# A change to a kernel

A Trainium2 kernel in raw Bass for eight cores. Each change is traced through the code before it is run; then its result is given, and at the end why.

## The inputs

From the reference program:

~~~python
D_MODEL = 1024
BATCH = 16
SEQ = 256
DEPTH = 4
DEC_BATCH = 4
DEC_SEQ = 1024
PAST_LEN = 256
GRID_W = 64
N_MIXERS = 2
N_DIFF_LAYERS = (DEPTH + 1) // 2
N_NA_LAYERS = DEPTH // 2
DIFF_DK = 64
DIFF_DV = 2 * DIFF_DK
DIFF_HEADS = D_MODEL // (2 * DIFF_DK)
NA_DH = 64
NA_HEADS = D_MODEL // NA_DH
NA_KH_MAX = 8
NA_KW = 16
NA_QB_W = 16
NA_KB_W = NA_QB_W + NA_KW
D_FF = 4 * D_MODEL
ROPE_BASE = 10000.0
EPS = 1e-6
NEG_INF = -1e30
def setup_inputs(seed: int = 0) -> dict:
    key = jax.random.key(seed)
    ks = jax.random.split(key, 40)
    def nrm(k, shape, scale=1.0):
        return jax.random.normal(k, shape, jnp.float32) * scale
    D = D_MODEL
    return {
        "x_prompt": nrm(ks[0], (BATCH, SEQ, D)),
        "x_sample": nrm(ks[1], (DEC_BATCH, DEC_SEQ, D)),
        "cache_diff_k": nrm(ks[2], (DEC_BATCH, N_DIFF_LAYERS, PAST_LEN, DIFF_HEADS, 2 * DIFF_DK)),
        "cache_diff_v": nrm(ks[3], (DEC_BATCH, N_DIFF_LAYERS, PAST_LEN, DIFF_HEADS, DIFF_DV)),
        "cache_na_k": nrm(ks[4], (DEC_BATCH, N_NA_LAYERS, PAST_LEN, NA_HEADS, NA_DH)),
        "cache_na_v": nrm(ks[5], (DEC_BATCH, N_NA_LAYERS, PAST_LEN, NA_HEADS, NA_DH)),
        "c": nrm(ks[6], (DEC_BATCH, D)),
        "c_ctx": nrm(ks[7], (D,)),
        "w_ada": nrm(ks[8], (DEPTH, D, 6 * D), 0.5 * D ** -0.5),
        "b_ada": nrm(ks[9], (DEPTH, 6 * D), 0.01),
        "norm_mix_g": 1.0 + nrm(ks[10], (DEPTH, D), 0.02),
        "norm_mlp_g": 1.0 + nrm(ks[11], (DEPTH, D), 0.02),
        "w_fc1": nrm(ks[12], (DEPTH, D, D_FF), D ** -0.5),
        "w_fc2": nrm(ks[13], (DEPTH, D_FF, D), D_FF ** -0.5),
        "w_qkv_diff": nrm(ks[14], (N_DIFF_LAYERS, D, 3 * D), D ** -0.5),
        "w_o_diff": nrm(ks[15], (N_DIFF_LAYERS, DIFF_HEADS * DIFF_DV, D), (DIFF_HEADS * DIFF_DV) ** -0.5),
        "q_norm_diff_g": 1.0 + nrm(ks[16], (N_DIFF_LAYERS, DIFF_DK), 0.02),
        "k_norm_diff_g": 1.0 + nrm(ks[17], (N_DIFF_LAYERS, DIFF_DK), 0.02),
        "lambda_q1": nrm(ks[18], (N_DIFF_LAYERS, DIFF_DK), 0.1),
        "lambda_k1": nrm(ks[19], (N_DIFF_LAYERS, DIFF_DK), 0.1),
        "lambda_q2": nrm(ks[20], (N_DIFF_LAYERS, DIFF_DK), 0.1),
        "lambda_k2": nrm(ks[21], (N_DIFF_LAYERS, DIFF_DK), 0.1),
        "subln_g": 1.0 + nrm(ks[22], (N_DIFF_LAYERS, DIFF_DV), 0.02),
        "w_qkv_na": nrm(ks[23], (N_NA_LAYERS, D, 3 * D), D ** -0.5),
        "w_o_na": nrm(ks[24], (N_NA_LAYERS, NA_HEADS * NA_DH, D), (NA_HEADS * NA_DH) ** -0.5),
        "q_norm_na_g": 1.0 + nrm(ks[25], (N_NA_LAYERS, NA_DH), 0.02),
        "k_norm_na_g": 1.0 + nrm(ks[26], (N_NA_LAYERS, NA_DH), 0.02),
        "rel_bias_na": nrm(ks[27], (N_NA_LAYERS, NA_HEADS, 2 * NA_KH_MAX - 1, 2 * NA_KW - 1), 0.1),
    }
~~~

## The kernel

This version passes the check below. Parts that the changes do not touch are left out, as marked.

~~~python
import math
from contextlib import ExitStack
import numpy as np
import concourse.bass as bass
import concourse.mybir as mybir
from concourse.bass_utils import run_bass_kernel_spmd
F32 = mybir.dt.float32
BF16 = mybir.dt.bfloat16
AF = mybir.ActivationFunctionType
ALU = mybir.AluOpType
AX = mybir.AxisListType
D = 1024
NT = 1024
DEPTH = 4
L_CTX = 256
EPS = 1e-6
MASKED = -30000.0
N_CORES = 8
NS = 4
def is_na(l):
    return l % 2 == 1
def spread(groups, extra):
    out = []
    for i, g in enumerate(groups):
        out += g + extra.get(i, [])
    return out
def late_norm(l, w, start):
    got = {start: [("nsq", l, w, 7, 1), ("nrs", l, w, 1)]}
    for i in range(4):
        got[start + 1 + i] = [("nap", l, w, 2 * i, 1), ("nap", l, w, 2 * i + 1, 1)]
    return got
def proj_order(l):
    groups, back = [], []
# ... lines 34 to 56 left out
    extra = late_norm(l, 0, 0) if l > 0 else {0: [("nrs", l, 0, 1)], **{
        1 + i: [("nap", l, 0, 2 * i, 1), ("nap", l, 0, 2 * i + 1, 1)] for i in range(4)}}
    if is_na(l):
        extra[43] = [("vex", l)]
        tail.append(("vxm", l))
    return [("ones", l)] + spread(groups, extra) + tail
def diff_order(l):
    ada = [("ada", 0, s) for s in range(4, 12)] + [("ada", 1, s) for s in range(4)] if l == 0 else \
        [("ada", l + 1, s) for s in range(12)]
    tiles = [(u, kb) for u in range(16) for kb in range(10)]
    out = [("ds", l) + tiles[0], ("ds", l) + tiles[1]]
    for n, (u, kb) in enumerate(tiles):
        if n + 2 < len(tiles):
            out.append(("ds", l) + tiles[n + 2])
        out.append(("dv", l, u, kb))
        if kb == 1 and u < len(ada):
            out.append(ada[u])
        if u > 0 and kb in (1, 3, 6):
            out.append(("de", l, u - 1, {1: 1, 3: 2, 6: 3}[kb]))
        if kb == 9:
            out.append(("de", l, u, 0))
    return out, [[("de", l, 15, 1)], [("de", l, 15, 2)], [("de", l, 15, 3)]]
def na_order(l):
# ... lines 80 to 86 left out
    for n, it in enumerate(stream):
        if n + 3 < len(stream):
            out.append(stream[n + 3])
        if it[0] == "ns":
            out.append(("nv",) + it[1:])
            if it[3] == 4:
                out.append(("ne", l, it[2]))
                if it[2] + 4 < 16:
                    out.append(("bt", l, it[2] + 4))
    return [("bt", l, 2), ("bt", l, 3)] + out, [[("nt", l, 15)]]
def o_order(l, late):
    groups = [[("o", l, m, hf)] for hf in range(2) for m in range(8)]
    extra = {}
    for i, items in enumerate(late):
        extra[i] = list(items)
    for n in range(16):
        m, hf = n % 8, n // 8
        if (m, hf) != (7, 1):
            extra[n + 2 if n < 14 else 15] = extra.get(n + 2 if n < 14 else 15, []) + [("nsq", l, 1, m, hf)]
    extra[9] = extra[9] + [("nrs", l, 1, 0)]
    for i in range(4):
        extra[10 + i] = extra[10 + i] + [("nap", l, 1, 2 * i, 0), ("nap", l, 1, 2 * i + 1, 0)]
    return [("modd", l, 1)] + spread(groups, extra)
F2_ORDER = [(m, hf) for m in range(6) for hf in range(2)] + [(6, 0), (7, 0), (6, 1), (7, 1)]
def mlp_order(l):
    pairs = [(s, hf) for s in (0, 1) for hf in (0,)] + [(s, 1) for s in (0, 1)]
    pairs += [(s, hf) for s in range(2, 8) for hf in range(2)]
    groups = [[("f1", l, 4 * s + m4, hf)] for s, hf in pairs for m4 in range(4)]
    extra = late_norm(l, 1, 0)
    ada = {0: [("ada", 1, s) for s in range(4, 12)], 1: [("ada", 2, s) for s in range(12)]}.get(l, [])
    cut = len(ada) // 2
    for i, it in enumerate(ada[:cut]):
        extra[20 + 7 * i] = [it]
    out = spread(groups, extra)
    late_modd = [("modd", l + 1, 0)] if l + 1 < DEPTH else []
    if l + 1 < DEPTH and is_na(l + 1):
        out += [("bt", l + 1, u) for u in range(2)]
    elif l + 1 < DEPTH:
        out.append(("tab", l + 1))
    for g, (m, hf) in enumerate(F2_ORDER):
        for q in range(4):
            out.append(("f2", l, m, hf, q))
            if l + 1 < DEPTH and q == 1 and g > 0:
                pm, phf = F2_ORDER[g - 1]
                out.append(("nsq", l + 1, 0, pm, phf))
                if (pm, phf) == (7, 0):
                    out += late_modd
                    out.append(("nrs", l + 1, 0, 0))
                    out += [("nap", l + 1, 0, c, 0) for c in range(8)]
            if l + 1 == DEPTH and q == 3:
                out.append(("y", m, hf))
        if g % 2 == 1 and cut + g // 2 < len(ada):
            out.append(ada[cut + g // 2])
    return out
def whole_order():
    out = [("ada", 0, s) for s in range(4)]
    out += [("nsq", 0, 0, c, hf) for hf in range(2) for c in range(8)]
    out += [("modd", 0, 0), ("nrs", 0, 0, 0)] + [("nap", 0, 0, c, 0) for c in range(8)] + [("tab", 0)]
    for l in range(DEPTH):
        out += proj_order(l)
        att, late = na_order(l) if is_na(l) else diff_order(l)
        out += att + o_order(l, late) + mlp_order(l)
    return with_loads(out)
def slab_key(it):
    kind = it[0]
# ... lines 152 to 165 left out
    first, last = {}, {}
    for n, it in enumerate(order):
# ... lines 168 to 174 left out
    for n, it in enumerate(order):
# ... lines 176 to 181 left out
NA_PARTS = {
# ... lines 183 to 188 left out
def build_program():
    nc = bass.Bass("TRN2", target_bir_lowering=False)
    order = whole_order()
    seen, nth, at = {}, {}, {}
    for n, it in enumerate(order):
        nth[it] = seen.get(it[0], 0)
        seen[it[0]] = nth[it] + 1
        at[it] = n
    last_use = {}
    for it in order:
# ... lines 199 to 201 left out
    for n, it in enumerate(order):
# ... lines 203 to 217 left out
    stream_na = {}
    for l in (1, 3):
        for it in order:
            if it[0] in ("ns", "nt") and it[1] == l:
                stream_na[it] = sum(1 for k in stream_na if k[1] == l)
    na_slot = {(it[1], n): it for it, n in stream_na.items()}
    def count(kind, it):
        return sum(1 for k in order[:at[it]] if k[0] == kind)
    kth = {}
    for it in order:
        if it[0] == "qf" and it[2] == 1:
            kth[it[1:]] = len(kth)
    def f2_n(l, m, hf):
        return 16 * l + F2_ORDER.index((m, hf))
    def diff_nth(it):
        return nth[it] - 32 * (it[1] // 2)
    ada_before = {it: count("ada", it) for it in order if it[0] in ("modd", "qk", "qn", "v", "de")}
    ot_before = {it: sum(1 for k in order[:at[it]] if k[0] == "de" and k[3] == 3) for it in order if it[0] == "ada"}
    CONST_SP, CONST_POOL = 16 * 8, 16 * 5
    def din(name, shape):
        return nc.dram_tensor(name, list(shape), F32, kind="ExternalInput").ap()
    def dout(name, shape):
        return nc.dram_tensor(name, list(shape), F32, kind="ExternalOutput").ap()
# ... lines 241 to 263 left out
    bias_d = din("bias", (2, 16, 128, 2048))
    y_d = dout("y", (128, 8, NT))
    nk_d = dout("nk", (DEPTH, 8, 128, NT))
    nv_d = dout("nv", (DEPTH, NT, D))
    es = ExitStack()
    with es:
        def sb(name, shape, dt):
            return es.enter_context(nc.sbuf_tensor(name, list(shape), dt))
        def sem(name):
            return es.enter_context(nc.semaphore(name))
        xT = sb("xT_sb", (128, 8, NT), F32)
# ... lines 275 to 286 left out
        PT = [work[:, 27136 + i * 1024:27136 + (i + 1) * 1024] for i in range(6)]
        PT32 = [work32[:, 13568 + i * 512:13568 + (i + 1) * 512] for i in range(6)]
        t1, t2, kst = PT32[0:2], PT32[2:4], PT32[4:6]
        qO = sb("qO", (128, 8, NT), BF16)
# ... lines 291 to 294 left out
        bt = [tabs[:, 0:2048], tabs[:, 2048:4096], hT32[:, 0:2048], hT32[:, 2048:4096]]
        bt = [b.rearrange("p (h n) -> p h n", h=2) for b in bt]
        tw = [sb("tw%d" % i, (128, 512), F32) for i in range(2)]
        twb = [t.bitcast(BF16) for t in tw]
        vst = [sb("vst%d" % i, (128, 512), F32) for i in range(2)]
        rs = [sb("rs%d" % i, (128, 512), F32) for i in range(2)]
        xs = [sb("xs%d" % i, (128, 512), F32) for i in range(2)]
        xsb = [t.bitcast(BF16) for t in xs]
# ... lines 303 to 306 left out
        rsn_osb = sb("rsn_osb", (128, 1040), F32)
        rsn = [rsn_osb[:, 0:512], rsn_osb[:, 512:1024]]
        osb = rsn_osb.rearrange("p (a n) -> p a n", a=8)
        modT = sb("modT", (128, DEPTH, 48), F32)
        modv = sb("modv", (128, DEPTH, 16), F32)
        badaT = sb("badaT", (128, DEPTH * 48), F32)
        gnorm = sb("gnorm", (128, DEPTH * 16), F32)
# ... lines 314 to 332 left out
        ps = es.enter_context(nc.psum_tensor("ps", [128, 4096], F32))
# ... lines 334 to 344 left out
        v_mm, v_act, v_bf, v_st = sem("v_mm"), sem("v_act"), sem("v_bf"), [sem("v_st0"), sem("v_st1")]
        vex_ld, vex_ok, bt_ld = sem("vex_ld"), sem("vex_ok"), [sem("bt_ld%d" % i) for i in range(4)]
        sd_mm, ex_d, av_d, ed_c, ed_u, ed_s, ed_t, ed_q, ed_ss, ed_ln, ed_rs, ed_on, ed_tr, ot_d = [
            sem(k) for k in ("sd_mm", "ex_d", "av_d", "ed_c", "ed_u", "ed_s", "ed_t", "ed_q", "ed_ss", "ed_ln", "ed_rs",
                             "ed_on", "ed_tr", "ot_d")]
        sn_mm, add_n, ex_n, av_n, en_rz, en_on, en_tr, ot_n = [
            sem(k) for k in ("sn_mm", "add_n", "ex_n", "av_n", "en_rz", "en_on", "en_tr", "ot_n")]
        o_mm, o_dve = sem("o_mm"), sem("o_dve")
        f1_mm, f1_relu, f1_sq, f2_mm, f2_dve = [sem(k) for k in ("f1_mm", "f1_relu", "f1_sq", "f2_mm", "f2_dve")]
        y_st = sem("y_st")
        def half(hf):
            return slice(hf * 512, (hf + 1) * 512)
        def bank(b):
            return ps[:, b * 512:(b + 1) * 512]
        def acc_d(a):
            return ps[:, (4 + a // 3) * 512 + (a % 3) * 130:(4 + a // 3) * 512 + (a % 3) * 130 + 129]
        def accs_d(b):
            na = (3, 3, 2)[b]
            return ps[:, (4 + b) * 512:(4 + b) * 512 + na * 130].rearrange("p (a n) -> p a n", n=130)[:, :, 0:129]
        def nsq_slot(it):
            return nsb[nth[it] % 4]
        def slab(it):
            return slabs[slab_buf[slab_key(it)]]
        def ring_bank(it):
            n = ring_a[it] - a_layer[it[1]]
            return (0, 1, 2, 3, 6, 7)[n % 6] if is_na(it[1]) else n % 4
        block = es.enter_context(nc.Block())
        @block.sync
        def sync_program(e):
# ... lines 374 to 381 left out
            e.dma_start(out=flag[:], in_=flag1_d).then_inc(const_sp, 16)
            e.dma_start(out=xT[:, :, half(1)], in_=x_d[:, :, half(1)]).then_inc(x_ld[1], 16)
            for it in order:
                kind, n = it[0], nth[it]
                if kind == "tab":
                    if n >= 1:
                        e.wait_ge(add_n, 48)
                    e.dma_start(out=tab[0], in_=cos_d).then_inc(tab_ld, 16)
                    e.dma_start(out=tab[1], in_=sin_d).then_inc(tab_ld, 16)
                elif kind == "bt":
# ... lines 392 to 397 left out
                        e.wait_ge(v_mm, 16 * (l + 1))
                    else:
                        e.wait_ge(add_n, 3 * (16 * (l // 2) + u - 3))
                    e.dma_start(out=bt[u % 4], in_=bias_d[l // 2, u].rearrange("p (h n) -> p h n", h=2)) \
                        .then_inc(bt_ld[u % 4], 16)
                elif kind == "v":
                    l, s, t = it[1:]
                    e.wait_ge(v_act, n + 1)
                    e.dma_start(out=nv_d[l][t * 128:(t + 1) * 128, half(s)], in_=vst[n % 2][:]) \
                        .then_inc(v_st[n % 2], 16)
                elif kind == "qf" and it[2] == 1:
                    l, X, c, hf = it[1:]
# ... lines 410 to 412 left out
                elif kind == "vex":
                    l = it[1]
                    e.wait_ge(v_bf, 16 * (l + 1))
                    e.wait_ge(ones_ok, l + 1)
                    for h in range(2):
# ... lines 418 to 421 left out
                elif kind == "y":
                    m, hf = it[1:]
                    e.wait_ge(f2_dve, f2_n(DEPTH - 1, m, hf) + 1)
                    e.dma_start(out=y_d[:, m, half(hf)], in_=xT[:, m, half(hf)]).then_inc(y_st, 16)
            e.wait_ge(v_st[0], 16 * 8 * DEPTH)
            e.wait_ge(v_st[1], 16 * 8 * DEPTH)
# ... lines 428 to 431 left out
        def pool_program(e):
# ... lines 433 to 449 left out
            for it in order:
# ... lines 451 to 508 left out
                elif kind == "de" and it[3] == 1:
                    U = 16 * (it[1] // 2) + it[2]
# ... lines 511 to 515 left out
        def pe_program(e):
            def ring_free(it):
# ... lines 518 to 532 left out
                else:
                    e.wait_ge(q_t1, diff_nth(old) + 1)
            e.wait_ge(const_sp, CONST_SP)
            e.wait_ge(const_pool, CONST_POOL)
            e.wait_ge(lam_p, 4)
            e.matmul(ps[:, 7 * 512:7 * 512 + 4], onesf[:, :], lamp[:, :], start=True, stop=True).then_inc(lam_mm, 1)
            for it in order:
                kind, n = it[0], nth[it]
# ... lines 541 to 543 left out
                if kind == "ada":
# ... lines 545 to 549 left out
                        e.wait_ge(ada_ok, n)
                    if ot_before[it]:
                        e.wait_ge(ot_d, ot_before[it])
                    for m in range(4):
                        for kc in range(8):
                            ins = e.matmul(ps[:, b * 512 + m:b * 512 + m + 1],
                                           slab(it)[:, kc * 512 + m * 128:kc * 512 + (m + 1) * 128],
                                           scb[:, kc:kc + 1], start=kc == 0, stop=kc == 7)
                    ins.then_inc(ada_mm, 1)
                elif kind == "nsq":
                    l, w, c, hf = it[1:]
                    if w == 1 and c == 0 and hf == 0:
                        if is_na(l):
                            e.wait_ge(ot_n, 16 * (l // 2 + 1))
                        else:
                            e.wait_ge(ed_c, 48 * (l // 2 + 1))
# ... lines 566 to 597 left out
                            ._wait_ge(q_cp, r + 1).then_inc(q_ro, 1)
                elif kind == "ds":
                    l, u, kb = it[1:]
                    c, hq = u // 2, u % 2
                    if n % 160 == 0:
                        e.wait_ge(q_t1, 32 * (l // 2 + 1))
                        e.wait_ge(v_act, 16 * (l + 1))
                        e.wait_ge(att_ld, 48 * (l + 1))
                    if kb == 0:
                        e.wait_ge(q_fin, nth["qf", l, 0, c, hq] + 1)
                    if kb in (0, 4) and hq == 0:
                        e.wait_ge(k_bf, kth[l, 1, c, kb // 4] + 1)
                    if n >= 2:
                        e.wait_ge(ex_d, n - 1)
# ... lines 612 to 616 left out
                    ins.then_inc(sd_mm, 1)
                elif kind == "dv":
                    l, u, kb = it[1:]
                    c, hq = u // 2, u % 2
                    U = 16 * (l // 2) + u
                    if n % 160 == 0:
                        e.wait_ge(v_bf, 16 * (l + 1))
                        e.wait_ge(ones_ok, l + 1)
                        e.wait_ge(q_ln, 32 * (l + 1))
                        e.wait_ge(q_t2, 32 * (l // 2 + 1))
                    e.wait_ge(ex_d, n + 1)
                    for a in range(8):
# ... lines 629 to 632 left out
                        V = V1d if own else Vsd
# ... lines 634 to 637 left out
                elif kind == "de" and it[3] == 3:
                    l, u = it[1:3]
                    U = 16 * (l // 2) + u
                    if U >= 1:
                        e.wait_ge(ot_d, U)
                    e.wait_ge(ada_ok, ada_before[it])
                    e.wait_ge(ed_on, U + 1)
                    for qb in range(4):
                        ins = e.matmul(ps[:, 7 * 512 + qb * 128:7 * 512 + (qb + 1) * 128],
                                       twb[U % 2][:, qb * 128:(qb + 1) * 128], identb[:], start=True, stop=True)
                    ins.then_inc(ed_tr, 1)
                elif kind == "ns":
                    l, u, k = it[1:]
                    c, h = u // 2, u % 2
                    R = stream_na[it]
                    if R == 0:
                        e.wait_ge(q_fin, 32 * (l + 1))
                        e.wait_ge(v_act, 16 * (l + 1))
                        e.wait_ge(att_ld, 48 * (l + 1))
                        e.wait_ge(k_bf, 16 * (l + 1))
                    if R >= 3:
                        old = na_slot[l, R - 3]
                        if old[0] == "ns":
                            e.wait_ge(ex_n, nth[old] + 1)
                        else:
                            e.wait_ge(ot_n, nth[old] + 1)
                    ex0 = 64 if h == 0 else 0
                    for p in range(2):
                        rows = slice(64 * p, 64 * p + 64)
                        o0 = (2 * (R % 3) + p) * 512
# ... lines 668 to 676 left out
                        else:
# ... lines 678 to 682 left out
                            ins = e.matmul(ps[:, o0 + mo:o0 + mo + 384], kg, q2[:, (k - 3) * 128:(k - 3) * 128 + 384],
                                           start=True, stop=True)
                    ins.then_inc(sn_mm, 1)
                elif kind == "nv":
                    l, u, k = it[1:]
                    c, h = u // 2, u % 2
                    U = 16 * (l // 2) + u
                    if n % 80 == 0:
                        e.wait_ge(v_bf, 16 * (l + 1))
                        e.wait_ge(ones_ok, l + 1)
                    if n % 80 == 3:
                        e.wait_ge(vex_ok, l // 2 + 1)
                    e.wait_ge(ex_n, n + 1)
                    for p in range(2):
                        if k == 0 and U >= 1:
                            e.wait_ge(en_on, U)
                        parts = [(qb, 128 * qb, 128, "c", False) for qb in range(4)] if k < 2 else NA_PARTS[k]
                        for qb, col, w, blk, every in parts:
                            if blk == "c":
                                V = Vsn[:, k, 2 * c + p, 0:65]
                            elif blk == "ex":
                                V = Vsn[:, 2 + h, 2 * c + p, 0:65]
                            elif every:
                                V = V1n[:, 4 * h + int(blk[1]), 2 * c + p, 0:65]
                            else:
                                V = Vsn[:, 3 + 2 * h + int(blk[1]), 2 * c + p, 0:65]
# ... lines 709 to 714 left out
                elif kind == "nt":
                    l, u = it[1:]
                    U = 16 * (l // 2) + u
                    R = stream_na[it]
                    if R >= 3:
                        e.wait_ge(ex_n, nth[na_slot[l, R - 3]] + 1)
                    e.wait_ge(en_on, U + 1)
                    for qb in range(4):
                        o0 = 2 * (R % 3) * 512 + qb * 128
                        ins = e.matmul(ps[:, o0:o0 + 128], twb[U % 2][:, qb * 128:(qb + 1) * 128], identb[:],
                                       start=True, stop=True)
                    ins.then_inc(en_tr, 1)
                elif kind == "o":
                    l, m, hf = it[1:]
                    if n % 16 < 4:
                        if is_na(l):
                            e.wait_ge(ex_n, 80 * (l // 2 + 1))
                            e.wait_ge(ot_n, 16 * (l // 2) + 15)
                        else:
                            e.wait_ge(ex_d, 160 * (l // 2 + 1))
                    else:
                        e.wait_ge(o_dve, n - 3)
                    for kc in range(8):
                        if m == 0:
                            e.wait_ge(ot_n if is_na(l) else ot_d, 16 * (l // 2) + 2 * kc + hf + 1)
                        ins = e.matmul(bank(n % 4), slab(it)[:, kc * 512 + (m % 4) * 128:kc * 512 + (m % 4) * 128 + 128],
                                       qO[:, kc, half(hf)], start=kc == 0, stop=kc == 7)
                    ins.then_inc(o_mm, 1)
                elif kind == "f1":
                    l, f, hf = it[1:]
                    if n % 64 < 4:
                        e.wait_ge(o_dve, 16 * l + 12 + n % 4 + 1)
                    else:
                        e.wait_ge(f1_relu, n - 3)
                    for kc in range(8):
                        if f == 0:
                            e.wait_ge(n_h, nth["nap", l, 1, kc, hf] + 1)
                        ins = e.matmul(bank(n % 4), slab(it)[:, kc * 512 + (f % 4) * 128:kc * 512 + (f % 4) * 128 + 128],
                                       h3[:, kc, half(hf)], start=kc == 0, stop=kc == 7)
# ... lines 754 to 770 left out
        def act_program(e):
# ... lines 772 to 774 left out
            for it in order:
# ... lines 776 to 802 left out
                elif kind == "qk":
                    l, X, c, hf = it[1:]
                    b = bank(ring_bank(it))
                    if n >= 2:
                        e.wait_ge(q_bo, n - 1)
                    e.activation(out=sqb[n % 2], in_=b, func=AF.Square)._wait_ge(q_mm, n + 1).then_inc(q_sq, 1)
                    if not is_na(l):
                        r = diff_nth(it)
                        if r >= 2:
                            e.wait_ge(q_ro, r - 1)
                        e.activation(out=tqb[r % 2], in_=b, func=AF.Copy).then_inc(q_cp, 1)
                elif kind == "qn":
                    if n >= 2:
# ... lines 816 to 820 left out
                elif kind == "v":
                    if n >= 2:
                        e.wait_ge(v_bf, n - 1)
                        e.wait_ge(v_st[n % 2], 16 * (n // 2))
                    e.activation(out=vst[n % 2][:], in_=bank(ring_bank(it)), func=AF.Copy) \
                        ._wait_ge(v_mm, n + 1).then_inc(v_act, 1)
                elif kind == "ds":
                    l, u, kb = it[1:]
# ... lines 829 to 837 left out
                elif kind == "de" and it[3] == 2:
                    U = 16 * (it[1] // 2) + it[2]
# ... lines 840 to 843 left out
                elif kind == "ns":
                    l, u, k = it[1:]
                    R = stream_na[it]
# ... lines 847 to 849 left out
                        e.wait_ge(k_st[n % 80 - 4], 16 * 8 * (l + 1))
                    if n >= 6:
                        e.wait_ge(av_n, n - 5)
                    if k >= 2:
                        e.wait_ge(add_n, 3 * (16 * (l // 2) + u) + k - 1)
                    e.activation(out=PT[n % 80 % 6], in_=ps[:, 1024 * (R % 3):1024 * (R % 3) + 1024], func=AF.Exp) \
                        ._wait_ge(sn_mm, n + 1).then_inc(ex_n, 1)
                elif kind == "f1":
                    if n >= 4:
                        e.wait_ge(f1_sq, n - 3)
# ... lines 860 to 862 left out
        def dve_program(e):
# ... lines 864 to 877 left out
            for it in order:
# ... lines 879 to 947 left out
                        ._wait_ge(vex_ld, 16 * 8 * (l // 2 + 1)).then_inc(vex_ok, 1)
                elif kind == "de":
                    l, u, part = it[1:]
                    c, hq = u // 2, u % 2
                    i = l // 2
                    U = 16 * i + u
                    rz, ss, o = erz[U % 2], ess[U % 2], rs[U % 2]
# ... lines 955 to 976 left out
                    elif part == 1:
                        e.tensor_reduce(out=ss[:, 0:4], in_=xs[1].rearrange("p (b n) -> p b n", b=4), axis=AX.X,
                                        op=ALU.add)._wait_ge(ed_q, U + 1).then_inc(ed_ss, 1)
                    elif part == 2:
                        if u == 0:
# ... lines 982 to 988 left out
                    else:
                        e.tensor_scalar(qO[:, c, half(hq)], bank(7), subg2[:, i:i + 1], None, op0=ALU.mult) \
                            ._wait_ge(ed_tr, U + 1).then_inc(ot_d, 1)
                elif kind == "ns" and it[3] >= 2:
                    l, u, k = it[1:]
                    R = stream_na[it]
                    cols = {2: slice(256, 768), 3: slice(0, 512), 4: slice(512, 1024)}[k]
                    S2 = ps[:, 1024 * (R % 3):1024 * (R % 3) + 1024].rearrange("p (h n) -> p h n", h=2)
                    e.wait_ge(bt_ld[u % 4], 16 * (4 * (l // 2) + u // 4 + 1))
                    e.tensor_tensor(out=S2, in0=S2, in1=bt[u % 4][:, :, cols], op=ALU.add) \
                        ._wait_ge(sn_mm, n + 1).then_inc(add_n, 1)
                elif kind == "ne":
                    l, u = it[1:]
                    U = 16 * (l // 2) + u
# ... lines 1003 to 1006 left out
                    if U >= 2:
                        e.wait_ge(en_tr, U - 1)
                        e.wait_ge(en_on, U - 1)
                    O = ps[:, 3072:4096].rearrange("p (h n) -> p h n", h=2)[:, :, 0:264]
                    O = O.rearrange("p h (b n) -> p h b n", n=66)
                    rz4 = rz.rearrange("p (h b) -> p h b", h=2)
                    e.reciprocal(out=rz4, in_=O[:, :, :, 64]).then_inc(en_rz, 1)
                    e.tensor_tensor(out=twb[U % 2][:, 0:512].rearrange("p (b h e) -> p h b e", b=4, h=2),
                                    in0=O[:, :, :, 0:64], in1=rz4.unsqueeze(3).to_broadcast([128, 2, 4, 64]),
                                    op=ALU.mult)._wait_ge(en_rz, U + 1).then_inc(en_on, 1)
                elif kind == "nt":
                    l, u = it[1:]
                    U = 16 * (l // 2) + u
                    e.tensor_copy(out=qO[:, u // 2, half(u % 2)], in_=bank(2 * (stream_na[it] % 3))) \
                        ._wait_ge(en_tr, U + 1).then_inc(ot_n, 1)
                elif kind == "o":
                    l, m, hf = it[1:]
                    e.scalar_tensor_tensor(out=xT[:, m, half(hf)], in0=bank(n % 4), scalar=modT[:, l, 16 + m:17 + m],
                                           in1=xT[:, m, half(hf)], op0=ALU.mult, op1=ALU.add) \
                        ._wait_ge(o_mm, n + 1).then_inc(o_dve, 1)
                elif kind == "f1":
                    l, f, hf = it[1:]
# ... lines 1029 to 1053 left out
def _token_order():
    half, g, b, r, e = np.meshgrid(np.arange(2), np.arange(4), np.arange(4), np.arange(4), np.arange(8),
                                   indexing="ij")
    return ((4 * g + r) * 64 + 32 * half + 8 * b + e).reshape(-1)
def _rope_tables(tokens):
    n_freq = 16
    freqs = (np.float32(10000.0) ** (-np.arange(n_freq, dtype=np.float32) / np.float32(n_freq))).astype(np.float32)
    ang_row = (tokens // 64).astype(np.float32)[None, :] * freqs[:, None]
    ang_col = (tokens % 64).astype(np.float32)[None, :] * freqs[:, None]
    ang = np.zeros((128, NT), np.float32)
    for p in range(128):
        d = p % 64
        ang[p] = ang_row[d % 16] if d < 32 else ang_col[d % 16]
    return np.cos(ang).astype(np.float32), np.sin(ang).astype(np.float32)
# ... lines 1068 to 1072 left out
    for half in range(2):
# ... lines 1074 to 1102 left out
_NC_CACHE = {}
def kernel(x_prompt, x_sample, cache_diff_k, cache_diff_v, cache_na_k, cache_na_v, c, c_ctx,
# ... lines 1105 to 1111 left out
    def col_t(v, ncol):
        return np.asarray(v, np.float32).reshape(ncol, 128).T
    def slabs_of(w, n):
        w = np.asarray(w, np.float32)
        k, m = w.shape[0] // 128, w.shape[1] // n
        return w.reshape(k, 128, n, m).transpose(2, 1, 0, 3).reshape(n, 128, k * m)
# ... lines 1118 to 1147 left out
    def chunks_t(x):
        return f(x.T.reshape(8, 128, NT).transpose(1, 0, 2))
# ... lines 1150 to 1172 left out
    R = res.results
    def tokens_of(y):
        return y.transpose(2, 1, 0).reshape(NT, D)
# ... lines 1176 to 1179 left out
    def gather(per_core, H):
        out = np.concatenate([a.reshape(2, 4, 256, D).transpose(1, 0, 2, 3) for a in per_core], axis=0)
        return np.ascontiguousarray(out.reshape(16, 2, 256, H, D // H)).astype(np.float32)
# ... lines 1183 to 1187 left out
~~~

## The check

Each version is built for the chip and then run in the instruction-level simulator with its race detector on. The run must end, and the outputs must be finite and agree with the reference within bounds. A version can fail by a data race, a semaphore race, a deadlock, NaN or inf, wrong values, a read of memory that it has not written, or a refusal by the build. The simulator fills memory that was never written with NaN and refuses most reads of bytes that still belong to an earlier tile.

## Change 1, to the kernel above

~~~diff
--- before.py
+++ after.py
@@ -60,6 +60,7 @@
         extra[43] = [("vex", l)]
         tail.append(("vxm", l))
     return [("ones", l)] + spread(groups, extra) + tail
+O_EARLY = (5, 6)
 def diff_order(l):
     ada = [("ada", 0, s) for s in range(4, 12)] + [("ada", 1, s) for s in range(4)] if l == 0 else \
         [("ada", l + 1, s) for s in range(12)]
@@ -73,6 +74,8 @@
             out.append(ada[u])
         if u > 0 and kb in (1, 3, 6):
             out.append(("de", l, u - 1, {1: 1, 3: 2, 6: 3}[kb]))
+        if kb == 8 and 9 <= u < 9 + O_EARLY[0]:
+            out.append(("o", l, u - 9, 0))
         if kb == 9:
             out.append(("de", l, u, 0))
     return out, [[("de", l, 15, 1)], [("de", l, 15, 2)], [("de", l, 15, 3)]]
@@ -87,6 +90,8 @@
     for n, it in enumerate(stream):
         if n + 3 < len(stream):
             out.append(stream[n + 3])
+            if out[-1][0] == "nt" and 8 <= out[-1][2] < 8 + O_EARLY[1]:
+                out.append(("o", l, out[-1][2] - 8, 0))
         if it[0] == "ns":
             out.append(("nv",) + it[1:])
             if it[3] == 4:
@@ -94,19 +99,27 @@
                 if it[2] + 4 < 16:
                     out.append(("bt", l, it[2] + 4))
     return [("bt", l, 2), ("bt", l, 3)] + out, [[("nt", l, 15)]]
+def o_rest(l):
+    return [(m, 0) for m in range(O_EARLY[l % 2], 8)] + [(m, 1) for m in range(8)]
 def o_order(l, late):
-    groups = [[("o", l, m, hf)] for hf in range(2) for m in range(8)]
-    extra = {}
-    for i, items in enumerate(late):
-        extra[i] = list(items)
-    for n in range(16):
-        m, hf = n % 8, n // 8
-        if (m, hf) != (7, 1):
-            extra[n + 2 if n < 14 else 15] = extra.get(n + 2 if n < 14 else 15, []) + [("nsq", l, 1, m, hf)]
-    extra[9] = extra[9] + [("nrs", l, 1, 0)]
+    groups = [[("o", l, m, hf)] for m, hf in o_rest(l)]
+    first = len(groups) - 8
+    extra = {i: [] for i in range(len(groups))}
+    head = [("modd", l, 1)]
+    if len(late) == 3:
+        head += late[0]
+        extra[0] += late[1]
+        extra[first - 1] += late[2]
+    else:
+        extra[first - 1] += late[0]
+    for m in range(8):
+        extra[first - 2 + m // 2].append(("nsq", l, 1, m, 0))
+    extra[first + 1].append(("nrs", l, 1, 0))
     for i in range(4):
-        extra[10 + i] = extra[10 + i] + [("nap", l, 1, 2 * i, 0), ("nap", l, 1, 2 * i + 1, 0)]
-    return [("modd", l, 1)] + spread(groups, extra)
+        extra[first + 2 + i] += [("nap", l, 1, 2 * i, 0), ("nap", l, 1, 2 * i + 1, 0)]
+    for m in range(7):
+        extra[first + m + 1].append(("nsq", l, 1, m, 1))
+    return head + spread(groups, extra)
 F2_ORDER = [(m, hf) for m in range(6) for hf in range(2)] + [(6, 0), (7, 0), (6, 1), (7, 1)]
 def mlp_order(l):
     pairs = [(s, hf) for s in (0, 1) for hf in (0,)] + [(s, 1) for s in (0, 1)]
@@ -221,18 +234,27 @@
             if it[0] in ("ns", "nt") and it[1] == l:
                 stream_na[it] = sum(1 for k in stream_na if k[1] == l)
     na_slot = {(it[1], n): it for it, n in stream_na.items()}
+    n_of_t = [nth[it] for it in order if it[0] == "ns" and it[3] >= 2]
     def count(kind, it):
         return sum(1 for k in order[:at[it]] if k[0] == kind)
     kth = {}
     for it in order:
         if it[0] == "qf" and it[2] == 1:
             kth[it[1:]] = len(kth)
+    def o_bank(it):
+        l, m, hf = it[1:]
+        if (m, hf) in o_rest(l):
+            return o_rest(l).index((m, hf)) % 4
+        return 2 * (stream_na["nt", l, m + 8] % 3) + 1 if is_na(l) else 7
+    def o_last(l, b):
+        return 16 * l + max(16 - len(o_rest(l)) + j + 1 for j in range(len(o_rest(l))) if j % 4 == b)
     def f2_n(l, m, hf):
         return 16 * l + F2_ORDER.index((m, hf))
     def diff_nth(it):
         return nth[it] - 32 * (it[1] // 2)
     ada_before = {it: count("ada", it) for it in order if it[0] in ("modd", "qk", "qn", "v", "de")}
     ot_before = {it: sum(1 for k in order[:at[it]] if k[0] == "de" and k[3] == 3) for it in order if it[0] == "ada"}
+    o_before = {it: count("o", it) for it in order if it[0] in ("ada", "de")}
     CONST_SP, CONST_POOL = 16 * 8, 16 * 5
     def din(name, shape):
         return nc.dram_tensor(name, list(shape), F32, kind="ExternalInput").ap()
@@ -296,7 +318,8 @@
         bt = [b.rearrange("p (h n) -> p h n", h=2) for b in bt]
         tw = [sb("tw%d" % i, (128, 512), F32) for i in range(2)]
         twb = [t.bitcast(BF16) for t in tw]
-        vst = [sb("vst%d" % i, (128, 512), F32) for i in range(2)]
+        vst2 = sb("vst2", (128, 1024), F32)
+        vst = [vst2[:, 0:512], vst2[:, 512:1024]]
         rs = [sb("rs%d" % i, (128, 512), F32) for i in range(2)]
         xs = [sb("xs%d" % i, (128, 512), F32) for i in range(2)]
         xsb = [t.bitcast(BF16) for t in xs]
@@ -307,6 +330,7 @@
         rsn_osb = sb("rsn_osb", (128, 1040), F32)
         rsn = [rsn_osb[:, 0:512], rsn_osb[:, 512:1024]]
         osb = rsn_osb.rearrange("p (a n) -> p a n", a=8)
+        sbias = [b.rearrange("p (h n) -> p h n", h=2) for b in (rsn_osb[:, 0:1024], vst2[:, :])]
         modT = sb("modT", (128, DEPTH, 48), F32)
         modv = sb("modv", (128, DEPTH, 16), F32)
         badaT = sb("badaT", (128, DEPTH * 48), F32)
@@ -398,12 +422,12 @@
                         e.wait_ge(v_mm, 16 * (l + 1))
                     else:
                         e.wait_ge(add_n, 3 * (16 * (l // 2) + u - 3))
-                    e.dma_start(out=bt[u % 4], in_=bias_d[l // 2, u].rearrange("p (h n) -> p h n", h=2)) \
+                    e.dma_start(out=bt[u % 4], in_=bias_d[l // 2, 2 * (u % 8) + u // 8].rearrange("p (h n) -> p h n", h=2)) \
                         .then_inc(bt_ld[u % 4], 16)
                 elif kind == "v":
                     l, s, t = it[1:]
                     e.wait_ge(v_act, n + 1)
-                    e.dma_start(out=nv_d[l][t * 128:(t + 1) * 128, half(s)], in_=vst[n % 2][:]) \
+                    e.dma_start(out=nv_d[l][t * 128:(t + 1) * 128, half(s)], in_=vst[n % 2]) \
                         .then_inc(v_st[n % 2], 16)
                 elif kind == "qf" and it[2] == 1:
                     l, X, c, hf = it[1:]
@@ -550,6 +574,8 @@
                         e.wait_ge(ada_ok, n)
                     if ot_before[it]:
                         e.wait_ge(ot_d, ot_before[it])
+                    if o_before[it]:
+                        e.wait_ge(o_dve, o_before[it])
                     for m in range(4):
                         for kc in range(8):
                             ins = e.matmul(ps[:, b * 512 + m:b * 512 + m + 1],
@@ -598,7 +624,7 @@
                             ._wait_ge(q_cp, r + 1).then_inc(q_ro, 1)
                 elif kind == "ds":
                     l, u, kb = it[1:]
-                    c, hq = u // 2, u % 2
+                    c, hq = u % 8, u // 8
                     if n % 160 == 0:
                         e.wait_ge(q_t1, 32 * (l // 2 + 1))
                         e.wait_ge(v_act, 16 * (l + 1))
@@ -617,7 +643,7 @@
                     ins.then_inc(sd_mm, 1)
                 elif kind == "dv":
                     l, u, kb = it[1:]
-                    c, hq = u // 2, u % 2
+                    c, hq = u % 8, u // 8
                     U = 16 * (l // 2) + u
                     if n % 160 == 0:
                         e.wait_ge(v_bf, 16 * (l + 1))
@@ -641,6 +667,8 @@
                     if U >= 1:
                         e.wait_ge(ot_d, U)
                     e.wait_ge(ada_ok, ada_before[it])
+                    if o_before[it]:
+                        e.wait_ge(o_dve, o_before[it])
                     e.wait_ge(ed_on, U + 1)
                     for qb in range(4):
                         ins = e.matmul(ps[:, 7 * 512 + qb * 128:7 * 512 + (qb + 1) * 128],
@@ -648,7 +676,7 @@
                     ins.then_inc(ed_tr, 1)
                 elif kind == "ns":
                     l, u, k = it[1:]
-                    c, h = u // 2, u % 2
+                    c, h = u % 8, u // 8
                     R = stream_na[it]
                     if R == 0:
                         e.wait_ge(q_fin, 32 * (l + 1))
@@ -657,10 +685,14 @@
                         e.wait_ge(k_bf, 16 * (l + 1))
                     if R >= 3:
                         old = na_slot[l, R - 3]
-                        if old[0] == "ns":
+                        if old[0] == "ns" and old[3] < 2:
                             e.wait_ge(ex_n, nth[old] + 1)
+                        elif old[0] == "ns":
+                            e.wait_ge(add_n, 48 * (l // 2) + 3 * old[2] + old[3] - 1)
                         else:
                             e.wait_ge(ot_n, nth[old] + 1)
+                            if 8 <= old[2] < 8 + O_EARLY[1]:
+                                e.wait_ge(o_dve, nth["o", l, old[2] - 8, 0] + 1)
                     ex0 = 64 if h == 0 else 0
                     for p in range(2):
                         rows = slice(64 * p, 64 * p + 64)
@@ -685,7 +717,7 @@
                     ins.then_inc(sn_mm, 1)
                 elif kind == "nv":
                     l, u, k = it[1:]
-                    c, h = u // 2, u % 2
+                    c, h = u % 8, u // 8
                     U = 16 * (l // 2) + u
                     if n % 80 == 0:
                         e.wait_ge(v_bf, 16 * (l + 1))
@@ -717,7 +749,11 @@
                     U = 16 * (l // 2) + u
                     R = stream_na[it]
                     if R >= 3:
-                        e.wait_ge(ex_n, nth[na_slot[l, R - 3]] + 1)
+                        old = na_slot[l, R - 3]
+                        if old[3] < 2:
+                            e.wait_ge(ex_n, nth[old] + 1)
+                        else:
+                            e.wait_ge(add_n, 48 * (l // 2) + 3 * old[2] + old[3] - 1)
                     e.wait_ge(en_on, U + 1)
                     for qb in range(4):
                         o0 = 2 * (R % 3) * 512 + qb * 128
@@ -726,24 +762,29 @@
                     ins.then_inc(en_tr, 1)
                 elif kind == "o":
                     l, m, hf = it[1:]
-                    if n % 16 < 4:
+                    if (m, hf) not in o_rest(l):
+                        if not is_na(l):
+                            e.wait_ge(ot_d, 16 * (l // 2) + 9 + m)
+                    elif o_rest(l).index((m, hf)) < 4:
                         if is_na(l):
                             e.wait_ge(ex_n, 80 * (l // 2 + 1))
+                            e.wait_ge(add_n, 48 * (l // 2 + 1))
                             e.wait_ge(ot_n, 16 * (l // 2) + 15)
                         else:
                             e.wait_ge(ex_d, 160 * (l // 2 + 1))
+                        e.wait_ge(o_dve, 16 * l + O_EARLY[l % 2])
                     else:
                         e.wait_ge(o_dve, n - 3)
                     for kc in range(8):
                         if m == 0:
-                            e.wait_ge(ot_n if is_na(l) else ot_d, 16 * (l // 2) + 2 * kc + hf + 1)
-                        ins = e.matmul(bank(n % 4), slab(it)[:, kc * 512 + (m % 4) * 128:kc * 512 + (m % 4) * 128 + 128],
+                            e.wait_ge(ot_n if is_na(l) else ot_d, 16 * (l // 2) + 8 * hf + kc + 1)
+                        ins = e.matmul(bank(o_bank(it)), slab(it)[:, kc * 512 + (m % 4) * 128:kc * 512 + (m % 4) * 128 + 128],
                                        qO[:, kc, half(hf)], start=kc == 0, stop=kc == 7)
                     ins.then_inc(o_mm, 1)
                 elif kind == "f1":
                     l, f, hf = it[1:]
                     if n % 64 < 4:
-                        e.wait_ge(o_dve, 16 * l + 12 + n % 4 + 1)
+                        e.wait_ge(o_dve, o_last(l, n % 4))
                     else:
                         e.wait_ge(f1_relu, n - 3)
                     for kc in range(8):
@@ -822,7 +863,7 @@
                     if n >= 2:
                         e.wait_ge(v_bf, n - 1)
                         e.wait_ge(v_st[n % 2], 16 * (n // 2))
-                    e.activation(out=vst[n % 2][:], in_=bank(ring_bank(it)), func=AF.Copy) \
+                    e.activation(out=vst[n % 2], in_=bank(ring_bank(it)), func=AF.Copy) \
                         ._wait_ge(v_mm, n + 1).then_inc(v_act, 1)
                 elif kind == "ds":
                     l, u, kb = it[1:]
@@ -850,10 +891,18 @@
                         e.wait_ge(k_st[n % 80 - 4], 16 * 8 * (l + 1))
                     if n >= 6:
                         e.wait_ge(av_n, n - 5)
-                    if k >= 2:
-                        e.wait_ge(add_n, 3 * (16 * (l // 2) + u) + k - 1)
-                    e.activation(out=PT[n % 80 % 6], in_=ps[:, 1024 * (R % 3):1024 * (R % 3) + 1024], func=AF.Exp) \
-                        ._wait_ge(sn_mm, n + 1).then_inc(ex_n, 1)
+                    if k < 2:
+                        e.activation(out=PT[n % 80 % 6], in_=ps[:, 1024 * (R % 3):1024 * (R % 3) + 1024], func=AF.Exp) \
+                            ._wait_ge(sn_mm, n + 1).then_inc(ex_n, 1)
+                    else:
+                        t = 48 * (l // 2) + 3 * u + k - 2
+                        e.activation(out=PT[n % 80 % 6].rearrange("p (h n) -> p h n", h=2), in_=sbias[t % 2], func=AF.Exp) \
+                            ._wait_ge(add_n, t + 1).then_inc(ex_n, 1)
+                elif kind == "nt" and it[2] >= 8:
+                    l, u = it[1:]
+                    U = 16 * (l // 2) + u
+                    e.activation(out=qO[:, u % 8, half(u // 8)], in_=bank(2 * (stream_na[it] % 3)), func=AF.Copy) \
+                        ._wait_ge(en_tr, U + 1).then_inc(ot_n, 1)
                 elif kind == "f1":
                     if n >= 4:
                         e.wait_ge(f1_sq, n - 3)
@@ -948,7 +997,7 @@
                         ._wait_ge(vex_ld, 16 * 8 * (l // 2 + 1)).then_inc(vex_ok, 1)
                 elif kind == "de":
                     l, u, part = it[1:]
-                    c, hq = u // 2, u % 2
+                    c, hq = u % 8, u // 8
                     i = l // 2
                     U = 16 * i + u
                     rz, ss, o = erz[U % 2], ess[U % 2], rs[U % 2]
@@ -994,8 +1043,15 @@
                     R = stream_na[it]
                     cols = {2: slice(256, 768), 3: slice(0, 512), 4: slice(512, 1024)}[k]
                     S2 = ps[:, 1024 * (R % 3):1024 * (R % 3) + 1024].rearrange("p (h n) -> p h n", h=2)
+                    t = 48 * (l // 2) + 3 * u + k - 2
+                    if t % 48 == 0:
+                        e.wait_ge(v_bf, 16 * (l + 1))
+                        e.wait_ge(v_st[0], 16 * 8 * (l + 1))
+                        e.wait_ge(v_st[1], 16 * 8 * (l + 1))
+                    if t % 48 >= 2:
+                        e.wait_ge(ex_n, n_of_t[t - 2] + 1)
                     e.wait_ge(bt_ld[u % 4], 16 * (4 * (l // 2) + u // 4 + 1))
-                    e.tensor_tensor(out=S2, in0=S2, in1=bt[u % 4][:, :, cols], op=ALU.add) \
+                    e.tensor_tensor(out=sbias[t % 2], in0=S2, in1=bt[u % 4][:, :, cols], op=ALU.add) \
                         ._wait_ge(sn_mm, n + 1).then_inc(add_n, 1)
                 elif kind == "ne":
                     l, u = it[1:]
@@ -1014,14 +1070,14 @@
                     e.tensor_tensor(out=twb[U % 2][:, 0:512].rearrange("p (b h e) -> p h b e", b=4, h=2),
                                     in0=O[:, :, :, 0:64], in1=rz4.unsqueeze(3).to_broadcast([128, 2, 4, 64]),
                                     op=ALU.mult)._wait_ge(en_rz, U + 1).then_inc(en_on, 1)
-                elif kind == "nt":
+                elif kind == "nt" and it[2] < 8:
                     l, u = it[1:]
                     U = 16 * (l // 2) + u
-                    e.tensor_copy(out=qO[:, u // 2, half(u % 2)], in_=bank(2 * (stream_na[it] % 3))) \
+                    e.tensor_copy(out=qO[:, u % 8, half(u // 8)], in_=bank(2 * (stream_na[it] % 3))) \
                         ._wait_ge(en_tr, U + 1).then_inc(ot_n, 1)
                 elif kind == "o":
                     l, m, hf = it[1:]
-                    e.scalar_tensor_tensor(out=xT[:, m, half(hf)], in0=bank(n % 4), scalar=modT[:, l, 16 + m:17 + m],
+                    e.scalar_tensor_tensor(out=xT[:, m, half(hf)], in0=bank(o_bank(it)), scalar=modT[:, l, 16 + m:17 + m],
                                            in1=xT[:, m, half(hf)], op0=ALU.mult, op1=ALU.add) \
                         ._wait_ge(o_mm, n + 1).then_inc(o_dve, 1)
                 elif kind == "f1":
~~~

### Trace

1. The diff, hunk by hunk.
   - `O_EARLY = (5, 6)` and `diff_order`: five half-0 `o` items inside the diff stream, at `kb == 8`, u = 9..13.
   - `na_order`: six `o` items, each after the issue of `nt` 8..13.
   - `o_rest`, `o_order`: shorter list of projections; new positions for the late `de`/`nt` items and for `nsq`, `nrs`, `nap`.
   - `build_program`: `n_of_t`, `o_bank`, `o_last`, `o_before`.
   - `vst2`, `sbias`: `vst` becomes two halves of one buffer; `sbias` views `rsn_osb` and `vst2`.
   - `bt` load: bias row `2 * (u % 8) + u // 8`.
   - Everywhere c, h = `u % 8, u // 8` (was `u // 2, u % 2`).
   - PE: waits on `o_dve` in `ada`, `de` part 3 and `ns`; `add_n` waits in `ns` and `nt`; `o` and `f1` waits and banks.
   - ACT: exp of biased scores from `sbias`; the `nt` copy for u >= 8. DVE: bias add out to `sbias`; the `nt` copy for u < 8; `o` bank.

2. Unit renumbering. The old unit u meant c = u // 2, h = u % 2, so its bias row was 2c + h. The new row `2 * (u % 8) + u // 8` is again 2c + h. In `ds`, `k_bf` is awaited only when `hq == 0`; units 0..7 are now exactly the eight chunks with hq = 0, so units 8..15 find those K tiles awaited earlier on the same queue. Half 0 of `qO` is complete after units 0..7, which the early `o` needs.

3. Early `o` in a diff layer, l = 0. At u = 9, kb 6 emits `de(0, 8, 3)`; kb 8 emits `o(0, 0, 0)` on bank 7. PE waits `ot_d >= 16 * 0 + 9 + 0 = 9`, that is, de units 0..8 have been read out of bank 7. Any `ada` issued earlier was awaited by that `de` through `ada_ok`. For m = 0 the loop waits `ot_d` up to 8, already met. Next users of bank 7: `ada` at u = 10, kb 1 waits `o_dve >= o_before = 1`; `de(0, 9, 3)` waits the same. Last early one, u = 13: m = 4, `ot_d >= 13`, same pattern. All awaited items are earlier in the common order. Is the slab resident? `slab_key` and `with_loads` are left out.

4. `o_order(0, late)` with three late groups. `o_rest(0)` is (5,0), (6,0), (7,0), then eight of half 1: 11 groups, `first = 3`. Head: `modd`, `de(15,1)`. `extra[0]`: `de(15,2)`. `extra[1]`: `nsq` 0, 1. `extra[2]`: `de(15,3)`, `nsq` 2, 3. Does `nsq(0,0)`, before `de(15,3)`, wait for something later? Its PE wait is `ed_c >= 48 * (0 // 2 + 1) = 48`. The wait count matches three per unit over sixteen units, and `de(15, 0)` was issued at kb 9 of u = 15, earlier. `o(0,1)`, the fourth group, waits `ot_d >= 16`, and `de(15,3)` precedes it. No item waits on a later one here. Banks 0..3 for the first four wait `ex_d >= 160`. `o_last(0, 0)`: j = 8 is the last with j % 4 == 0, giving 16 - 11 + 9 = 14; consistent with the fifteen-plus-one numbering.

5. Bias add in NA layer 1. Operands: `in0` PSUM, `in1` SBUF, output SBUF float32: one PSUM input, which VectorE permits. t = 0 waits `v_bf >= 32`, `v_st` 256 each, so `vst2` has no pending reader. The `rsn` side: `sn_mm` follows PE's `q_fin >= 64` wait; its remaining readers are in left-out lines. t = 2 waits `ex_n >= n_of_t[0] + 1`, the exp that read slot 0. ACT reads after `add_n >= t + 1`. PE reuses score banks after `add_n`; for old = ("ns", 1, u, k) the value `3u + k - 1` is t + 1, counting that add. Correct.

6. `ot_n` now has two incrementing engines. Can nt 8 on ACT overtake nt 7 on DVE? PE waits `ot_n >= nth[old] + 1` when it reuses nt 7's slot three stream entries later. A unit has five `ns` entries, and `ne` 8 must have finished before `nt` 8, so that reuse precedes `nt` 8 on PE. ACT's increment needs `en_tr` from that later transpose. Ordered, as far as the stream (partly left out) shows.

7. Early `o` in NA. With R the slot index of `nt` m + 8, the projection goes to bank `2 * (R % 3) + 1`, the transpose to bank `2 * (R % 3)`. The transpose's wait on R - 3 frees both banks; the slot's next `ns` waits `ot_n` and `o_dve >= nth["o", l, old[2] - 8, 0] + 1`. Different banks, so no collision between the ACT copy and PE.

8. `o_order(1, late)`: `na_order` returns `[[("nt", l, 15)]]`, length 1, so the `else` branch runs: `extra[first - 1] += late[0]`. `o_rest(1)` = (6,0), (7,0), plus eight of half 1: 10 groups, `first = 2`. So `nt` 15 goes into `extra[1]`. Then `extra[first - 2 + m // 2].append(("nsq", l, 1, m, 0))`: m = 0, 1 go to `extra[0]`; m = 2, 3 to `extra[1]`. The emitted order is:
   - `modd(1,1)`
   - `o(6,0)`, `nsq(0,0)`, `nsq(1,0)`
   - `o(7,0)`, `nt(15)`, `nsq(2,0)`, `nsq(3,0)`
   - `o(0,1)`, ...

9. Does `nsq(1, 1, 0, 0)` wait for anything emitted after it? The PE code, untouched, reads `if w == 1 and c == 0 and hf == 0:` and, under `is_na(l)`, `e.wait_ge(ot_n, 16 * (l // 2 + 1))`. With l = 1 that is `ot_n >= 16`.
   - Increments on `ot_n`: one per `nt`, from DVE for u < 8 and from ACT for u >= 8.
   - Before this point units 0..14 have been transposed, giving 15; the first `o` items' own wait, `16 * (l // 2) + 15`, agrees with that count.
   - The sixteenth is ACT's copy of unit 15, which carries `_wait_ge(en_tr, U + 1)` with U = 15, so it needs `en_tr >= 16`.
   - That `en_tr` increment is on the last matmul of `("nt", 1, 15)`, emitted on the same PE program after `o(7,0)`, behind the blocked wait.

   PE waits for ACT, ACT waits for a PE instruction after PE's wait.

10. Could something release it? The wait sits in PE's stream and is not skipped; PE walks `for it in order`. The Trainium skill's tensor-engine page describes only LDWEIGHTS being pulled ahead, with matmuls kept in program order, so the transpose of unit 15 cannot start early. `with_loads` is left out; its name and its call on the finished list show slab loads being added, and the list's own order is what places `nsq` ahead of `nt`. In the old code `late[0]` sat in `extra[0]` and `nsq(0,0)` in `extra[2]`, so the wait was met; the move of both reversed them.

11. The diff layer escapes because its branch of the wait uses `ed_c`, finished by part 0 (step 4). `o(0,1)` in NA also waits `ot_n` up to 16 but lies after `nt` 15, so it would be fine alone.

12. Weighing. The cycle of step 9 is on every schedule in layer 1. Steps 2 to 7 leave no printed race or wrong value ahead of it in layer 0 or in the NA stream; the residual doubts are in left-out lines (slab residency, `rsn` readers). The forecast is a hang at the first NA layer's `nsq(0,0)`, PE stuck on `ot_n >= 16` with the count at 15.

Verdict before the run: it deadlocks (chance of passing: 3 in 100).

### Result

The version deadlocked.

~~~text
DeadlockException: Deadlock detected!
simulate(): machine quiescent with 10 timeline(s) still parked — deadlock:
  Core 0: PE waits for ACT, ACT waits for PE.
  Core 0: PE is stuck at I-8112 (EventSemaphore, just before kernel.py:592): ot_n (Sem172) is 15 and must be >= 16. ACT I-19371 (Activation, kernel.py:904) would add 1, but ACT is stuck at it; 16 more instructions would add to it.
  Core 0: ACT is stuck at I-19371 (Activation, kernel.py:904): en_tr (Sem171) is 15 and must be >= 16. PE I-8133 (Matmult, kernel.py:760) would add 1, but comes 21 instructions after I-8112, where PE is stuck; 16 more instructions would add to it.
  Core 0: DVE is stuck at I-22148 (TensorScalarPtr, kernel.py:1080): o_mm (Sem173) is 23 and must be >= 24. PE I-8127 (Matmult, kernel.py:781) would add 1, but comes 15 instructions after I-8112, where PE is stuck; 40 more instructions would add to it.
  Core 0: PL is stuck at I-745 (EventSemaphore, just before kernel.py:479): o_mm (Sem173) is 23 and must be >= 28. PE I-8127 (Matmult, kernel.py:781) would add 1, but comes 15 instructions after I-8112, where PE is stuck; 40 more instructions would add to it.
  Core 0: SP is stuck at I-235 (EventSemaphore, just before kern
~~~

## Trying a fix

Steps 8 and 9 found this: PE I-8112 is `nsq(1, 1, 0, 0)` needing `ot_n` 16 at 15; ACT I-19371 needs `en_tr` 16 from PE I-8133, 21 instructions later. `nt` 15 must precede that `nsq`; its queue position is the fault, and the wait protects PSUM reuse.

~~~diff
--- before.py
+++ after.py
@@ -112,5 +112,5 @@
         extra[first - 1] += late[2]
     else:
-        extra[first - 1] += late[0]
+        extra[0] += late[0]
     for m in range(8):
         extra[first - 2 + m // 2].append(("nsq", l, 1, m, 0))
~~~

In layers 1 and 3 `nt` 15 now follows `o(6,0)` and precedes `nsq` 0 and 1, since `late[0]` is added to `extra[0]` first. Its own waits concern earlier items, and its bank lies outside banks 0 and 1 of the two projections around it. The counts stay the same. What remains is a fault hidden behind the hang: later layers, the left-out buffer readers and the final values have not been exercised. The run already cleared the early projections of both layer kinds, which favours a pass. Chance of passing: 85 in 100.

The patched version passed the check.

The pass confirms that emitting `nt` 15 before the first half-0 `nsq` removes the hang in layers 1 and 3; the patched version was not run on a chip. It cures the fault with no wait added or loosened. On PE, `o(7,0)` now follows `nt` 15 and its `en_on` wait. That the `ot_n` wait protects PSUM reuse was a guess: the `nsq` bank is in left-out lines.

## Why change 1 failed

The deciding rule comes from the code: an engine's stream cannot pass its own wait, so the item that leads to the last counted increment has to stand before that wait on the same engine. Before the change, `late[0]` in `extra[0]` kept it there. The debugging page of the Trainium skill names unsatisfiable semaphore waits as a cause of hangs, so a chip running this program would hang too (not run).

The trace in hindsight. The forecast was right, and for the real cause. Steps 8 and 9 decided it, and they hold: the emitted order for l = 1, then the untouched `ot_n` wait set against 15 earlier increments. The "fifteen-plus-one numbering" of step 4 matches nothing in the code: layer 0 numbers five early projections and then the eleven of `o_rest(0)`. Recounts hold: `o_last(0, 0)` is 16 - 11 + 9 = 14; the `v_st` wait is 16 * 8 * 2 = 256; `first` is 3 and 2. Steps 3, 4, 5, 6 and 11 lean on left-out lines: slab residency, the `ed_c` increments, the `rsn` readers and the `na_order` stream. Layer 0 ran through its `o` items in the failing run, and the patched version passed the check, which settles those doubts for the simulator.

To carry over. When a change moves items in an order that every engine walks, take each wait, edited or not, such as `ot_n >= 16`, and check for each layer kind that every item of the waiting engine on which the last counted increment depends, directly or through another engine, is still emitted before the waiting item.
